# A change to a kernel

A Trainium2 kernel in raw Bass. Each change is traced through the code before it is run; then its result is given, and at the end why.

## The inputs

From the reference program:

~~~python
D_MODEL = 1024
BATCH = 1
SEQ = 256
DEPTH = 2
HEAD_DIM = 64
N_MIX_HEADS = D_MODEL // HEAD_DIM
CONV_WIDTH = D_MODEL // 4
CONV_GROUPS = CONV_WIDTH // HEAD_DIM
RET_HEADS = (N_MIX_HEADS - CONV_GROUPS) // 2
MOBA_HEADS = N_MIX_HEADS - CONV_GROUPS - RET_HEADS
RET_WIDTH = RET_HEADS * HEAD_DIM
MOBA_WIDTH = MOBA_HEADS * HEAD_DIM
IN_COLS = 4 * RET_WIDTH + 3 * MOBA_WIDTH + 3 * CONV_WIDTH
CONV_K = 3
RET_CHUNK = 128
MOBA_BLOCK = 256
MOBA_TOPK = 3
MOBA_Q_CHUNK = 16
REL_BUCKETS = 32
REL_MAX_DIST = 128
ROPE_BASE = 10000.0
D_FF = 256 * ((8 * D_MODEL // 3 + 255) // 256)
DN_ALPHA = (2.0 * DEPTH) ** 0.25
DN_BETA = (8.0 * DEPTH) ** -0.25
LN_EPS = 1e-5
F32 = jnp.float32
CTX_LEN = 256
GRID_W = 64
N_Q_HEADS = 8
N_KV_HEADS = 2
GQA_GROUP = N_Q_HEADS // N_KV_HEADS
Q_WIDTH = N_Q_HEADS * HEAD_DIM
KV_WIDTH = N_KV_HEADS * HEAD_DIM
CONV_WIDTH_2 = D_MODEL - Q_WIDTH
CONV_KERNEL = 31
IN_COLS_2 = Q_WIDTH + 2 * KV_WIDTH + 2 * CONV_WIDTH_2
Q_BLOCK = 128
def setup_inputs(seed=0):
    out = dict(first_inputs(seed))
    for name, value in second_inputs(seed + 1).items():
        if name != "x":
            out[name + "_2"] = value
    return out
def setup_inputs(seed=0):
    import zlib
    import numpy as np
    out = dict(_drawn_inputs(seed))
    spreads = {}
    factors = {'rel_bias': 3.522,
     'q_gain_2': 8.0,
     'k_gain_2': 8.0,
     'conv_b_2': 3.861,
     'ln_g_2': 4.602,
     'ln_b_2': 5.14,
     'beta_attn_2': 5.265,
     'beta_conv_2': 5.383,
     'final_g_2': 2.825}
    for name, (base, spread) in spreads.items():
        noise = np.random.default_rng([zlib.crc32(name.encode()), seed]).standard_normal(out[name].shape)
        drawn = base * np.exp(spread * noise) if base else spread * noise
        out[name] = __import__('jax').numpy.asarray(drawn.astype(out[name].dtype))
    for name, factor in factors.items():
        out[name] = (out[name] * factor).astype(out[name].dtype)
    return out
~~~

## The kernel

This version passes the check below. Parts that the changes do not touch are left out, as marked.

~~~python
from contextlib import ExitStack
import concourse.bass as bass
import numpy as np
from concourse import mybir
F32 = mybir.dt.float32
I32 = mybir.dt.int32
U32 = mybir.dt.uint32
ALU = mybir.AluOpType
ACT = mybir.ActivationFunctionType
AX = mybir.AxisListType.X
P = 128
D = 1024
# ... lines 13 to 17 left out
RET_H, MOBA_H = 6, 6
# ... lines 19 to 21 left out
FT = FF // P
# ... lines 23 to 32 left out
EH, EK, TOPK = 8, 128, 16
PICKS = EH * TOPK
N_EXP = EK * EK
LOW = -3.0e38
RING = 8
# ... lines 38 to 72 left out
class Count:
    def __init__(self):
        self.n, self.reg, self.per = 0, 0, 0
# ... lines 76 to 78 left out
    def value(self):
        return self.n if self.per == 0 else self.n + self.reg * self.per
    def enter(self, reg, per):
        self.reg, self.per, self.start = reg, per, self.n
    def leave(self, rounds):
        assert self.n - self.start == self.per, (self.n - self.start, self.per)
        self.n = self.start + self.per * rounds
        self.per = 0
def program(nc, A, out):
    with ExitStack() as ctx:
# ... lines 89 to 97 left out
        row_landed = [sem(f"row_landed{i}") for i in range(RING)]
# ... lines 99 to 134 left out
        catT_ready = sem("catT_ready")
# ... lines 136 to 143 left out
        conv_done = sem("conv_done")
# ... lines 145 to 150 left out
        dots_ready = sem("dots_ready")
        gelu_ready = sem("gelu_ready")
# ... lines 153 to 156 left out
        rel_dram = nc.dram_tensor("rel_dram", (MOBA_H, 2 * S - 1), F32, kind="Internal")
        bias_dram = nc.dram_tensor("bias_dram", (P, MOBA_H * 3 * P), F32, kind="Internal").ap()
# ... lines 159 to 171 left out
        ROWS = sbuf("ROWS", [P, RING, D])
        H = sbuf("H", [P, TT, D])
        ACC = sbuf("ACC", [P, TT, D])
        PROD = sbuf("PROD", [P, D])
        IDX = sbuf("IDX", [P, TT, PICKS], I32)
        IDXS = sbuf("IDXS", [P, 2, RING2], I32)
        WGT = sbuf("WGT", [P, TT, PICKS])
        DOT = sbuf("DOT", [P, TT, PICKS])
# ... lines 180 to 184 left out
        COEF = sbuf("COEF", [P, TT, PICKS])
# ... lines 186 to 223 left out
        BESIDE = (lambda k: ROWS[:, k, :], row_landed, RING)
        ALONE = (lambda k: W[:, k // 4, (k % 4) * D:(k % 4 + 1) * D], row_landed2, RING2)
        def gather_rows(pool, ring, table, src, n0, n=PICKS):
            slot, landed, size = ring
            with pool.Fori(0, n // (2 * size)) as e:
                for half in range(2):
                    pool.wait_ge(rows_used, e * 2 * size + n0 + half * size + 1)
                    nc.gpsimd.tensor_copy(IDXS[:, half, 0:size], src(e * 2 + half)).then_inc(idx_copied, 1)
                    for k in range(size):
                        pool.wait_ge(rows_used, e * 2 * size + n0 + half * size + k + 1)
                        pool.sem_inc(gather_issued, 1)
                        if k == 0:
                            pool.wait_ge(idx_copied, e * 2 + n0 // size + half + 1)
                            pool.sem_inc(gather_issued, 1)
                        nc.gpsimd.indirect_dma_start(
                            slot(k), None, tables[table], bass.IndirectOffsetOnAxis(IDXS[:, half, k:k + 1], 0),
                        ).then_inc(landed[k], 16)
        def dot_step(dve, ring, h, k, n, before):
            slot, landed, size = ring
            dve.wait_ge(landed[k], (n + before) * 16 + 16)
            nc.vector.tensor_tensor_reduce(slot(k), slot(k), h, 1.0, 0.0, ALU.mult, ALU.add,
                                           DOTS[:, k:k + 1]).then_inc(rows_used, 1)
        def dots_out(dve, ring, dots, n, link):
            size = ring[2]
            dve.wait_ge(rows_used, n * size + 2 * size)
            link(nc.vector.tensor_copy(dots, DOTS[:, 0:size]))
        def dot_round(dve, ring, h, dots, n, before, link):
            for k in range(ring[2]):
                dot_step(dve, ring, h, k, n, before)
            dots_out(dve, ring, dots, n, link)
        def sum_round(dve, ring, acc, coef, n, before):
            slot, landed, size = ring
            for k in range(size):
                dve.wait_ge(landed[k], (n + before) * 16 + 16)
                dve.wait_ge(rows_used, n * size + size + k)
                nc.vector.scalar_tensor_tensor(acc, slot(k), coef(k), acc, ALU.mult, ALU.add).then_inc(rows_used, 1)
# ... lines 260 to 296 left out
        with ExitStack() as ph:
            SCR = sbuf("SCR", [16, P], at=ph)
            SCS = sbuf("SCS", [16, P], at=ph)
            REL = sbuf("REL", [REL_BUCKETS + 1, MOBA_H], at=ph)
            BUCK = sbuf("BUCK", [REL_BUCKETS + 1, 2 * S - 1], at=ph)
            RELT = sbuf("RELT", [MOBA_H, 2 * S - 1], at=ph)
            HANK = sbuf("HANK", [P, MOBA_H, 3 * P], at=ph)
            BIAS = sbuf("BIASS", [P, MOBA_H, 3 * P], at=ph)
            with nc.Block() as block:
                groups = Groups()
                @block.tensor
                def _(pe):
# ... lines 309 to 317 left out
                    nc.tensor.matmul(PS[0:MOBA_H, b, 0:2 * S - 1], REL[:], BUCK[:], start=True,
# ... lines 319 to 322 left out
                    for h in range(MOBA_H):
# ... lines 324 to 338 left out
                def _(act):
# ... lines 340 to 342 left out
                    nc.scalar.copy(RELT[:], PS[0:MOBA_H, 1, 0:2 * S - 1]).then_inc(act_step, 1)
# ... lines 344 to 346 left out
                    for h in range(MOBA_H):
                        for first, n, o in ((P, P, 0), (0, 2 * P, P)):
                            src = bass.AP(rel_dram, h * (2 * S - 1) + first, [[1, P], [1, n]])
                            act.dma_start(HANK[:, h, o:o + n], src).then_inc(late_rows_loaded, 16)
                    mod_act(act, groups, 0)
                    for h in range(MOBA_H):
                        act.wait_ge(groups_done, groups.of("bias", h))
                        nc.scalar.copy(BIAS[:, h, :], PS[:, groups.at["bias", h, "bank"], 0:3 * P]).then_inc(score_read, 1)
                    act.wait_ge(score_read, MOBA_H)
# ... lines 356 to 371 left out
        def stream_buffers(ph, latent):
# ... lines 373 to 375 left out
            B["T1"] = PROD[:, 0:TT * 320].rearrange("p (t n) -> p t n", t=TT)
# ... lines 377 to 404 left out
            B["J"] = sbuf("J", [P, 2, PICKS], U32, at=ph)
            B["JF"] = sbuf("JF", [P, 2, PICKS], at=ph)
            B["EI"] = sbuf("EI", [P, 2 + TT, PICKS], at=ph)
# ... lines 408 to 414 left out
        def stream_pe(pe, groups, B, latent):
# ... lines 416 to 500 left out
            transposes(pe, banks, groups, "yT", lambda t, k: B["Y"][:, t, k * P:(k + 1) * P], 4, catT_ready, 0)
            pe.wait_ge(catT_ready, 2)
            for half in range(2):
# ... lines 504 to 514 left out
                if half == 0:
                    pe.wait_ge(merged_ready, 2)
                    transposes(pe, banks, groups, "oT", lambda t, k: B["O"][:, t, k * P:(k + 1) * P], 4, catT_ready, 2)
                    pe.wait_ge(catT_ready, 4)
# ... lines 519 to 583 left out
        def stream_act(act, groups, B, l, latent):
# ... lines 585 to 644 left out
            for name, k0, beta in (("yT", 4, TAPS2 + 2), ("oT", 0, TAPS2 + 1)):
                for j in range(2):
# ... lines 647 to 650 left out
                    ins.then_inc(catT_ready, 1)
# ... lines 652 to 679 left out
        def stream_dve(dve, link, groups, B, SRC, l, latent):
# ... lines 681 to 691 left out
            def sum_squares(src, width, n=TT):
                i = cur["stat"] % 2
                for t in range(n):
                    ins = nc.vector.tensor_tensor_reduce(PROD[:, 0:width], src(t), src(t), 1.0, 0.0, ALU.mult,
# ... lines 696 to 748 left out
            if latent:
                for h in range(KVH):
                    nc.vector.tensor_copy(B["KT"][:, h, 0:S], KTC[:].rearrange("p l h s -> p (l h) s")[:, bass.ds(l * KVH + h, 1), :].rearrange("p o s -> p (o s)"))
                link(nc.vector.tensor_copy(B["V"][:, 0:TT, :], VC[:].rearrange("p l t n -> p l (t n)")[:, bass.ds(l, 1), :].rearrange("p o n -> p (o n)").rearrange("p (t n) -> p t n", t=TT)))
            dve.sem_inc(rot_ready, 1)
# ... lines 754 to 915 left out
        with ExitStack() as ph:
            PROJ = sbuf("PROJ1", [P, TT, QKV1], at=ph)
            DEC = sbuf("DEC", [P, RET_H, 3 * P], at=ph)
            BIAS = sbuf("BIAS", [P, MOBA_H, 3 * P], at=ph)
            PP = sbuf("PP", [P, 4 * 3 * P], at=ph)
            CF = sbuf("CF", [P, 6 * S], at=ph)
# ... lines 922 to 925 left out
            NM = sbuf("NM1", [P, 2 * MOBA_H], at=ph)
            SUM = sbuf("SUM1", [P, 2, 2 * MOBA_H], at=ph)
# ... lines 928 to 941 left out
            APAD = CF[:, 0:4 * (S + 2)].rearrange("p (i j s) -> p i j s", i=2, j=2)
            HC = PP[:, 0:1024].rearrange("p (i j s) -> p i j s", i=2, j=2)
            HG = [PP[:, 1024:1536].rearrange("p (j s) -> p j s", j=2), PROJ[:, 0, 2048:2560].rearrange("p (j s) -> p j s", j=2)]
            PAIRS = FT // 2
# ... lines 946 to 949 left out
            V_ROUNDS = PICKS // RING
            with nc.Fori(0, L) as l:
                with nc.Block() as block:
                    groups = Groups()
                    taken = {}
                    @block.tensor
                    def _(pe):
# ... lines 957 to 985 left out
                        for h in range(RET_H + 1):
                            if h < RET_H:
# ... lines 988 to 1003 left out
                        for i in range(MOBA_H + 2):
                            if i < MOBA_H:
# ... lines 1006 to 1011 left out
                            if 1 <= i <= MOBA_H:
# ... lines 1013 to 1030 left out
                        transposes(pe, banks, groups, "yT", lambda t, k: YR[:, t, k * P:(k + 1) * P], 3, catT_ready, 0)
                        pe.wait_ge(merged_ready, 2)
                        transposes(pe, banks, groups, "oT", lambda t, k: YM[:, t, k * P:(k + 1) * P], 3, catT_ready, 2)
                        pe.wait_ge(catT_ready, 4)
# ... lines 1035 to 1076 left out
                        with pe.Fori(0, (PAIRS - 3) // 2) as it:
                            for i in (2, 3):
                                up(i, i % 2, it * 2)
                                down(i - 1, (i - 1) % 2, it * 2)
                        taken["per"] = groups.n - at_loop
                        groups.n += taken["per"] * ((PAIRS - 3) // 2 - 1)
                        up(PAIRS - 1, 0, 0)
                        down(PAIRS - 2, 1, 0)
                        down(PAIRS - 1, 0, 0, last=True)
                    @block.sync
                    def _(sp):
# ... lines 1088 to 1094 left out
                            load(c)
                        sp.dma_start(DEC[:].rearrange("p h n -> p (h n)"), A["decay"]).then_inc(consts_loaded, 16)
                        sp.dma_start(BIAS[:].rearrange("p h n -> p (h n)"), bias_dram).then_inc(consts_loaded, 16)
                        for c in range(4, 10):
                            sp.wait_ge(groups_done, groups.of(*last[c - 4]))
                            load(c)
                        up_v = A["w_up"].rearrange("l (k p) (h f n) -> l f h p k n", p=P, h=2, n=2 * P)[l]
                        down_v = A["w_down"].rearrange("l (f j p) n -> l f p j n", p=P, j=2)[l]
                        def load_up(i, r):
                            for half in range(2):
                                sp.dma_start(wslot(r, DK, 512)[:, :, half * 2 * P:(half + 1) * 2 * P], up_v[i, half]
                                             ).then_inc(up_loaded[r], 16)
                        def load_down(i, r):
                            sp.dma_start(wslot(2 + r, 2, D), down_v[i]).then_inc(down_loaded[r], 16)
                        sp.wait_ge(groups_done, groups.of("u", 3))
                        load_down(0, 0)
                        sp.wait_ge(groups_done, groups.of("u", 5))
                        load_down(1, 1)
                        sp.wait_ge(groups_done, groups.of("ms", MOBA_H - 1))
                        for i, name in enumerate(("ln1_g", "ln1_b")):
                            sp.dma_start(PROJ[:, i, 0:D], A[name].rearrange("(o l) n -> l o n", o=1)[l].to_broadcast([P, D])
                                         ).then_inc(late_rows_loaded, 16)
                        sp.wait_ge(groups_done, groups.of("mix", 0, 1))
                        load_up(0, 0)
                        sp.wait_ge(groups_done, groups.of("mix", 1, 1))
                        load_up(1, 1)
                        for i, name in enumerate(("ln2_g", "ln2_b")):
                            sp.dma_start(PROJ[:, i, D:2 * D], A[name].rearrange("(o l) n -> l o n", o=1)[l].to_broadcast([P, D])
                                         ).then_inc(rows_loaded, 16)
                        per = taken["per"]
                        sp.wait_ge(groups_done, groups.of("up", 0, 1))
                        load_up(2, 0)
                        sp.wait_ge(groups_done, groups.of("down", 0))
                        load_down(2, 0)
                        with sp.Fori(0, (PAIRS - 3) // 2) as it:
                            sp.wait_ge(groups_done, it * per + groups.of("up", 1, 1))
                            load_up(it * 2 + 3, 1)
                            sp.wait_ge(groups_done, it * per + groups.of("down", 1))
                            load_down(it * 2 + 3, 1)
                            sp.wait_ge(groups_done, it * per + groups.of("up", 2, 1))
                            load_up(it * 2 + 4, 0)
                            sp.wait_ge(groups_done, it * per + groups.of("down", 2))
                            load_down(it * 2 + 4, 0)
                        sp.wait_ge(rows_used, RING + 2 * PICKS)
                        sp.dma_start(cs_dram[l], PROD[:]).then_inc(stored, 16)
                        sp.wait_ge(stored, 16)
                    @block.scalar
                    def _(act):
                        def bank(*name):
                            act.wait_ge(groups_done, groups.of(*name))
                            return groups.at[name + ("bank",)]
                        for j in range(DK // 2):
                            b = bank("xT", j)
                            nc.scalar.copy(XT[:, 2 * j:2 * j + 2, :].rearrange("p k s -> p (k s)"), PS[:, b, :]).then_inc(xT_ready, 1)
                        for c, (o, n) in enumerate(PROJ_CH):
                            for t in range(TT):
                                b = bank("proj", c, t)
                                nc.scalar.copy(PROJ[:, t, o:o + n], PS[:, b, 0:n]).then_inc(proj_ready, 1)
                        for j in range(6):
                            b = bank("u", j)
                            nc.scalar.copy(CONV[:, j, :], PS[:, b, 0:S]).then_inc(conv_in_ready, 1)
                        act.wait_ge(proj_ready, TT * NPC)
                        nc.scalar.activation(PROJ[:, :, RG:RG + RW], PROJ[:, :, RG:RG + RW], ACT.Silu).then_inc(silu_ready, 1)
                        act.wait_ge(rot_ready, 1)
                        for j in range(3):
                            b = bank("mqk", j)
                            nc.scalar.copy(MT(2 * j), PS[:, b, 0:S])
                            nc.scalar.copy(MT(2 * j + 1), PS[:, b, S:2 * S]).then_inc(qkT_ready, 1)
                        for j in range(3):
                            b = bank("rqk", j)
                            nc.scalar.copy(RT[:, 2 * j:2 * j + 2, :].rearrange("p k s -> p (k s)"), PS[:, b, :]).then_inc(qkT_ready, 1)
                        root(act, TT * RET_H, 0, 1.0 / HD, 0)
                        for i in range(MOBA_H):
                            act.wait_ge(max_ready, i + 1)
                            nc.scalar.activation(PR[:, i % 2, 0:P], PR[:, i % 2, 0:P], ACT.Exp, bias=NM[:, 2 * i:2 * i + 1],
                                                 accum_out=SUM[:, 0, i:i + 1])
                            nc.scalar.activation(PR[:, i % 2, P:3 * P], PR[:, i % 2, P:3 * P], ACT.Exp, bias=NM[:, 2 * i + 1:2 * i + 2],
                                                 accum_out=SUM[:, 0, MOBA_H + i:MOBA_H + i + 1]).then_inc(probs_ready, 1)
                        for name, k0 in (("yT", 0), ("oT", 3)):
                            for j in range(2):
                                b = bank(name, j)
                                n = 2 - j
                                nc.scalar.copy(CT[:, k0 + 2 * j:k0 + 2 * j + n, :].rearrange("p k s -> p (k s)"), PS[:, b, 0:n * S]).then_inc(catT_ready, 1)
                        act.wait_ge(dots_ready, 1)
                        nc.scalar.activation(DOT[:, 0, :], DOT[:, 0, :], ACT.Gelu).then_inc(gelu_ready, 1)
                        root(act, TT, 1, 1.0, 0)
                        for j in range(DK // 2):
                            b = bank("x1T", j)
                            nc.scalar.copy(XT[:, 2 * j:2 * j + 2, :].rearrange("p k s -> p (k s)"), PS[:, b, :]).then_inc(xT_ready, 1)
                        per = taken["per"]
                        def hidden(i, r, lap, glap):
                            act.wait_ge(groups_done, groups.of("up", i, 0) + glap)
                            if i >= 2:
                                act.wait_ge(conv_done, i + lap)
                            nc.scalar.copy(APAD[:, r, :, 2:2 + S], PS[:, 2 * r, :].rearrange("p (j s) -> p j s", j=2)).then_inc(up_read, 1)
                            act.wait_ge(conv_done, i + 2 + lap)
                            nc.scalar.activation(HC[:, r], HC[:, r], ACT.Gelu).then_inc(gelu_done, 1)
                        act.wait_ge(conv_done, 1)
                        hidden(0, 0, 0, 0)
                        hidden(1, 1, 0, 0)
                        with act.Fori(0, (PAIRS - 3) // 2) as it:
                            hidden(2, 0, it * 2, it * per)
                            hidden(3, 1, it * 2, it * per)
                        hidden(PAIRS - 1, 0, 0, 0)
                        root(act, TT, 2, 1.0, 0)
                    @block.vector
                    def _(dve):
                        link = dve_chain(dve)
                        dve.sem_inc(rows_used, RING)
                        link(nc.vector.tensor_copy(PROD[:], H[:].rearrange("p t d -> p (t d)")[:, bass.ts(l, D)]))
                        link(nc.vector.tensor_copy(COEF[:, 1, :], WGT[:].rearrange("p t d -> p (t d)")[:, bass.ts(l, PICKS)]))
                        nc.vector.tensor_scalar(ALPHAI[:], ident, ALPHA, None, ALU.mult)
                        link(nc.vector.memset(GP[:, :, 0:2], 0.0))
# ... lines 1208 to 1214 stand in the diff
                        link.count.leave(EARLY)
                        taken["dots"] = EARLY * RING
                        def dots(n):
                            for _ in range(n):
                                e, k = divmod(taken["dots"], RING)
                                dot_step(dve, BESIDE, PROD[:], k, e, before)
                                if k == RING - 1:
                                    dots_out(dve, BESIDE, DOT[:, 0, e * RING:(e + 1) * RING], e, link)
                                taken["dots"] += 1
                        dve.wait_ge(proj_ready, TT * NPC)
                        cos, sin = (angles(c).to_broadcast([P, TT, 12, 32]) for c in (C_COS1, C_SIN1))
                        qk = PROJ[:, :, 0:2 * RW].rearrange("p t (h d) -> p t h d", h=12)
                        qr = QROT.rearrange("p t (h d) -> p t h d", h=12)
                        for half, (f1, f2, op) in enumerate(((cos, sin, ALU.subtract), (sin, cos, ALU.add))):
                            nc.vector.tensor_tensor(T1, qk[:, :, :, 0:32], f1, ALU.mult)
                            link(nc.vector.tensor_tensor(T2, qk[:, :, :, 32:64], f2, ALU.mult))
                            ins = nc.vector.tensor_tensor(qr[:, :, :, half * 32:half * 32 + 32], T1, T2, op)
                            if half == 0:
                                link(ins)
                        ins.then_inc(rot_ready, 1)
                        dve.wait_ge(conv_in_ready, 6)
                        dve.wait_ge(rot_ready, 1)
                        link(nc.vector.tensor_tensor(GP[:, :, 2:2 + S], CONV[:, 2:4, :], CONV[:, 4:6, :], ALU.mult))
                        for k in range(3):
                            for j in range(2):
                                tap = COLS[:, 3 * FT + 2 * k + j:3 * FT + 2 * k + j + 1]
                                if k == 0:
                                    ins = nc.vector.tensor_scalar(CT[:, 6 + j, :], GP[:, j, 0:S], tap, None, ALU.mult)
                                else:
                                    ins = nc.vector.scalar_tensor_tensor(CT[:, 6 + j, :], GP[:, j, k:k + S], tap, CT[:, 6 + j, :], ALU.mult, ALU.add)
                            link(ins)
                        nc.vector.tensor_tensor(CT[:, 6:8, :], CT[:, 6:8, :], CONV[:, 0:2, :], ALU.mult).then_inc(conv_ready, 1)
                        dve.wait_ge(consts_loaded, 32)
                        for h in range(RET_H):
                            dve.wait_ge(groups_done, groups.of("rs", h))
                            if h >= 2:
# ... lines 1251 to 1257 stand in the diff
                        def spread(ap):
                            return ap.rearrange("p (t h o) -> p t h o", t=TT, o=1).to_broadcast([P, TT, RET_H, HD])
                        raw = PS[:, 4:6, 0:RW].rearrange("p t (h d) -> p t h d", h=RET_H)
                        yr = YR.rearrange("p t (h d) -> p t h d", h=RET_H)
                        link(nc.vector.tensor_reduce(NM[:, 0:12].rearrange("p (t h) -> p t h", t=TT), raw, AX, ALU.add))
                        link(nc.vector.tensor_scalar(NM[:, 0:12], NM[:, 0:12], 1.0 / HD, None, ALU.mult))
                        link(nc.vector.tensor_tensor(yr, raw, spread(NM[:, 0:12]), ALU.subtract))
                        link(nc.vector.tensor_tensor(SQ, YR, YR, ALU.mult))
                        nc.vector.tensor_reduce(st[:, 0, 0:12].rearrange("p (t h) -> p t h", t=TT),
                                                SQ.rearrange("p t (h d) -> p t h d", h=RET_H), AX, ALU.add).then_inc(stat_ready, 1)
                        def scores(i):
                            dve.wait_ge(groups_done, groups.of("ms", i))
                            if i >= 2:
                                dve.wait_ge(groups_done, groups.of("pT", i - 2))
                            ins = nc.vector.scalar_tensor_tensor(PR[:, i % 2, :], PS[:, groups.at["ms", i, "bank"], 0:3 * P], HD ** -0.5,
                                                                 BIAS[:, i, :], ALU.mult, ALU.add)
                            ins.then_inc(act_in_ready, 1)
                            dve.wait_ge(act_in_ready, i + 1)
                            nc.vector.tensor_reduce(NM[:, 2 * i:2 * i + 1], PR[:, i % 2, 0:P], AX, ALU.max, negate=True)
                            nc.vector.tensor_reduce(NM[:, 2 * i + 1:2 * i + 2], PR[:, i % 2, P:3 * P], AX, ALU.max, negate=True
                                                    ).then_inc(max_ready, 1)
                        scores(0)
                        dve.wait_ge(root_ready, 1)
                        link(nc.vector.reciprocal(ri[:, 0, 0:12], rt[:, 0, 0:12]))
                        link(nc.vector.tensor_tensor(yr, yr, spread(ri[:, 0, 0:12]), ALU.mult))
                        dve.wait_ge(silu_ready, 1)
                        nc.vector.tensor_tensor(YR, YR, PROJ[:, :, RG:RG + RW], ALU.mult).then_inc(merged_ready, 1)
                        for i in range(MOBA_H):
                            if i + 1 < MOBA_H:
                                scores(i + 1)
                            dve.wait_ge(groups_done, groups.of("pT", i))
# ... lines 1289 to 1302 stand in the diff
                                cols = slice(c * 512, (c + 1) * 512)
                                nc.vector.scalar_tensor_tensor(X[:, t, cols], X[:, t, cols], ALPHA, PS[:, groups.at["mix", c, t, "bank"], :],
                                                               ALU.mult, ALU.add).then_inc(mix_read, 1)
                        dve.wait_ge(mix_read, 4)
                        def norm(halves, i, rows):
                            for t in range(TT):
                                nc.vector.bn_stats(BN[:, t, 0:6], halves(t, 0))
                                link(nc.vector.bn_stats(BN[:, t, 6:12], halves(t, 1)))
                                link(nc.vector.bn_aggr(BN[:, t, 12:14], BN[:, t, 0:12]))
                            nc.vector.tensor_copy(st[:, i % 2, 0:TT], BN[:, :, 13]).then_inc(stat_ready, 1)
                            dve.wait_ge(root_ready, i + 1)
                            link(nc.vector.reciprocal(ri[:, i % 2, 0:TT], rt[:, i % 2, 0:TT]))
                            for t in range(TT):
                                for n in range(2):
                                    ins = nc.vector.tensor_scalar(X[:, t, n * 512:(n + 1) * 512], halves(t, n), BN[:, t, 12:13],
                                                                  ri[:, i % 2, t:t + 1], ALU.subtract, ALU.mult)
                            link(ins)
                            link(nc.vector.tensor_tensor(X[:], X[:], PROJ[:, 0:1, rows:rows + D].to_broadcast([P, TT, D]), ALU.mult))
# ... lines 1321 to 1332 stand in the diff
                                for j in range(2):
                                    c = k * FT + j
                                    tap = COLS[:, 2 * i + c:2 * i + c + 1] if pair is None else COLS[:, bass.ds(pair * 2 + c, 1)]
                                    if k == 0:
                                        ins = nc.vector.tensor_scalar(HC[:, r, j, :], APAD[:, r, j, 0:S], tap, None, ALU.mult)
                                    else:
                                        ins = nc.vector.scalar_tensor_tensor(HC[:, r, j, :], APAD[:, r, j, k:k + S], tap, HC[:, r, j, :], ALU.mult, ALU.add)
                                if k < 2:
# ... lines 1341 to 1349 stand in the diff
                                down_before = groups.of("down", 0) if i == 2 else groups.of("down", 1)
                                if i == PAIRS - 1:
                                    down_before = groups.of("down", 2) + per * ((PAIRS - 3) // 2 - 1)
# ... lines 1353 to 1366 stand in the diff
                    @block.gpsimd
                    def _(pool):
                        idx = IDX[:].rearrange("p t n -> p (t n)")
                        for i, table in enumerate(("peer_u_2", "peer_v_2")):
                            gather_rows(pool, BESIDE, table, lambda e: idx[:, bass.ds(l * PICKS + e * RING, RING)], i * PICKS)
                phase_end()
        AR = ROWS[:].rearrange("p k d -> p (k d)")
        KX = AR[:, 0:2 * D].rearrange("p (t d) -> p t d", t=TT)
        KS = AR[:, 2 * D:4 * D].rearrange("p (t d) -> p t d", t=TT)
        KGATE = AR[:, 4 * D:5 * D]
        KVS = AR[:, 5 * D:5 * D + TT * 2 * KVW].rearrange("p (t n) -> p t n", t=TT)
        KD = AR[:, 6 * D:6 * D + TT * 2 * KVW].rearrange("p (t h c d) -> p t h c d", t=TT, h=KVH, c=2)
        KW = CT
        def keys_pe(pe, banks, groups, B):
            pe.wait_ge(keys_loaded, 16 * 6)
            b = banks.take(cols_ready, 2)
            nc.tensor.transpose(PS[:, b, 0:16], B["MODR"][:], ident[0:16, 0:16]).then_inc(groups_done, groups.mark("kcols"))
            groups.at["kcols", "bank"] = b
            pe.wait_ge(norm_ready, 2 * TT)
            transposes(pe, banks, groups, "kxT", lambda t, k: KS[:, t, k * P:(k + 1) * P], DK, xT_ready, 8)
            pe.wait_ge(xT_ready, 12)
            for t in range(TT):
                b = banks.take(proj_ready, 4 + t + 1)
                matmul_rows(pe, b, (0, 2 * KVW), lambda k: XT[:, k, t * P:(t + 1) * P], lambda k: KW[:, k, :], DK).then_inc(
                    groups_done, groups.mark("kproj", t))
                groups.at["kproj", t, "bank"] = b
            pe.wait_ge(rot_ready, 2)
            transposes(pe, banks, groups, "kT", lambda t, k: KD[:, t, k].rearrange("p c d -> p (c d)"), KVH, qkT_ready, 3)
        def keys_sp(sp, B):
            sp.wait_ge(picks_ready, 2 * TT)
            for dst, src in ((KX, cx_dram.rearrange("p (t d) -> p t d", t=TT)), (KS, cs_dram.rearrange("t p d -> p t d")),
                             (KGATE, mod_dram[0, 1:2, 5 * D:6 * D].to_broadcast([P, D])),
                             (B["GAIN"][:, 1, :], A["k_gain_2"][1:2, :].to_broadcast([P, HD])),
                             (B["MODR"][:], mod_dram[1, 1:2, 0:2 * D].rearrange("o (k p) -> (o k) p", p=P)),
                             (KW[:], wview("w_in_2", 1)[:, :, QW:QKV2])):
                sp.dma_start(dst, src).then_inc(keys_loaded, 16)
        def keys_act(act, groups, B):
            root(act, TT, 7, 1.0 / D, 1)
            act.wait_ge(cols_ready, 2)
            for j in range(DK // 2):
                act.wait_ge(groups_done, groups.of("kxT", j))
                for k in range(2):
                    ins = nc.scalar.activation(XT[:, 2 * j + k, :], PS[:, groups.at["kxT", j, "bank"], k * S:(k + 1) * S], ACT.Identity,
                                               bias=B["MODC"][:, 2 * j + k:2 * j + k + 1], scale=B["MODC"][:, 8 + 2 * j + k:9 + 2 * j + k])
                ins.then_inc(xT_ready, 1)
            for t in range(TT):
                act.wait_ge(groups_done, groups.of("kproj", t))
                nc.scalar.copy(KVS[:, t, :], PS[:, groups.at["kproj", t, "bank"], 0:2 * KVW]).then_inc(proj_ready, 1)
            root(act, TT * KVH, 8, 1.0 / HD, 1)
            act.wait_ge(groups_done, groups.of("kT", 0))
            nc.scalar.copy(KTC[:, 1], PS[:, groups.at["kT", 0, "bank"], :].rearrange("p (k s) -> p k s", k=KVH)).then_inc(qkT_ready, 1)
        def keys_dve(dve, link, groups, B, statistic, inverse, step):
            k4 = KVS[:, :, 0:KVW].rearrange("p t (h d) -> p t h d", h=KVH)
            if step == 0:
                dve.wait_ge(keys_loaded, 16 * 6)
                link(nc.vector.tensor_tensor(KS, KS, KGATE.rearrange("p (o d) -> p o d", o=1).to_broadcast([P, TT, D]), ALU.mult))
                link(nc.vector.tensor_tensor(KX, KX, KS, ALU.add))
                for t in range(TT):
                    ins = nc.vector.tensor_tensor_reduce(PROD[:], KX[:, t, :], KX[:, t, :], 1.0, 0.0, ALU.mult, ALU.add, st[:, 1, t:t + 1])
                    if t == 0:
                        link(ins)
                statistic(ins)
            elif step == 1:
                r = inverse(7, TT)
                for t in range(TT):
                    nc.vector.tensor_scalar(KS[:, t, :], KX[:, t, :], r[:, t:t + 1], None, ALU.mult).then_inc(norm_ready, 1)
                dve.wait_ge(groups_done, groups.of("kcols"))
                b = groups.at["kcols", "bank"]
                nc.vector.tensor_copy(B["MODC"][:, 0:8], PS[:, b, 0:8])
                nc.vector.tensor_scalar(B["MODC"][:, 8:16], PS[:, b, 8:16], 1.0, None, ALU.add).then_inc(cols_ready, 1)
            elif step == 2:
                dve.wait_ge(proj_ready, 4 + TT)
                nc.vector.tensor_copy(VC[:, 1], KVS[:, :, KVW:2 * KVW])
                sq = PROD[:, 0:TT * KVW].rearrange("p (t h d) -> p t h d", t=TT, h=KVH)
                link(nc.vector.tensor_tensor(sq, k4, k4, ALU.mult))
                statistic(nc.vector.tensor_reduce(st[:, 0, 0:4].rearrange("p (t h) -> p t h", t=TT), sq, AX, ALU.add))
            else:
                r = inverse(8, TT * KVH)
                link(nc.vector.tensor_tensor(k4, k4, r[:, 0:4].rearrange("p (t h o) -> p t h o", t=TT, o=1).to_broadcast([P, TT, KVH, HD]), ALU.mult))
                for c in range(2):
                    ins = nc.vector.tensor_tensor(KD[:, :, :, c, :], k4, B["GAIN"][:, 1:2, :].rearrange("p (t o) d -> p t o d", t=1).to_broadcast([P, TT, KVH, HD]), ALU.mult)
                ins.then_inc(rot_ready, 1)
        with ExitStack() as ph:
            B = stream_buffers(ph, True)
            for l in range(L):
                with nc.Block() as block:
# ... lines 1453 to 1466 left out
                    def _(act):
                        stream_act(act, groups, B, l, True)
                        for t in range(TT):
# ... lines 1470 to 1472 left out
                            act.wait_ge(dots_ready, t + 1)
                            nc.scalar.activation(DOT[:, t, :], DOT[:, t, :], ACT.Gelu).then_inc(gelu_ready, 1)
                    @block.vector
                    def _(dve):
                        link = dve_chain(dve)
                        search_keys, search_pairs, softmax_tail, statistic, inverse = stream_dve(dve, link, groups, B, X, l, True)
                        dve.sem_inc(rows_used, RING2)
                        rounds = PICKS // RING2
                        before = l * 2 * TT * rounds
# ... lines 1482 to 1485 left out
                        def dot_rounds(t, first, n):
                            with dve.Fori(first, first + n) as e:
                                link.count.enter(e - first, 1)
                                dot_round(dve, ALONE, H[:, t, :], DOT[:, t, bass.ts(e, RING2)], e + 2 * t * rounds, before, link)
                            link.count.leave(n)
                        def sum_rounds(t, first, n):
                            with dve.Fori(first, first + n) as e:
                                sum_round(dve, ALONE, ACC[:, t, :], lambda k: COEF[:, t, bass.ds(e * RING2 + k, 1)], e + (2 * t + 1) * rounds, before)
                        def coefficients(t):
                            dve.sem_inc(dots_ready, 1)
                            softmax_tail(t)
                            dve.wait_ge(gelu_ready, t + 1)
                            link(nc.vector.tensor_tensor(COEF[:, t, :], DOT[:, t, :], WGT[:, t, :], ALU.mult))
                        def onto_stream(t):
                            dve.wait_ge(rows_used, RING2 + 2 * (t + 1) * PICKS)
# ... lines 1501 to 1526 left out
                    def _(pool):
                        stream_pool(pool, groups, B)
                        pool.wait_ge(groups_done, groups.of("pq", TT - 1, 1))
                        half = PICKS // 2
                        for t in range(TT):
                            for i in range(2):
                                pool.wait_ge(picks_ready, 2 * t + i + 1)
                                gather_rows(pool, ALONE, "peer_u_2", lambda e: IDX[:, t, bass.ds(e * RING2 + i * half, RING2)],
                                            2 * t * PICKS + i * half, half)
                            gather_rows(pool, ALONE, "peer_v_2", lambda e: IDX[:, t, bass.ds(e * RING2, RING2)], (2 * t + 1) * PICKS)
# ... lines 1537 to 1562 left out
def constants():
# ... lines 1564 to 1588 left out
    decay = np.zeros((P, RET_H, 3 * P), np.float32)
    for h in range(RET_H):
# ... lines 1591 to 1595 left out
    return {"consts": c, "buckets": buckets, "decay": decay.reshape(P, RET_H * 3 * P)}
# ... lines 1597 to 1614 left out
~~~

## The check

Each version is built for the chip and then run in the instruction-level simulator with its race detector on. The run must end, and the outputs must be finite and agree with the reference within bounds. A version can fail by a data race, a semaphore race, a deadlock, NaN or inf, wrong values, a read of memory that it has not written, or a refusal by the build. The simulator fills memory that was never written with NaN and refuses most reads of bytes that still belong to an earlier tile. The race detector takes semaphore waits and drains, with what follows from them, as order. Queue order serves between TensorE's matmuls and transposes, except in the row-tile case below; on another engine it does not order a compute instruction's write after an earlier compute instruction's read, whatever the distance. It also counts as data races, when nothing orders them, two engines on one PSUM bank and 32-partition quadrant, reads included; two matmuls from different row tiles of one tiling mode into one bank and quadrant; and two Pool instructions in which different Q7 cores both read or both write the same 16 partitions, the cores being counted from each operand's start partition. A wait on an engine's compute instruction covers its earlier compute instructions. Most reads of SBUF or PSUM bytes last written under another tensor's name are refused, padding included.

## Change 1, to the kernel above

~~~diff
--- before.py
+++ after.py
@@ -1208,7 +1208,7 @@
                         dve.wait_ge(groups_done, groups.of("cols"))
                         nc.vector.tensor_copy(COLS[:], PS[:, 0, 0:3 * FT + 6]).then_inc(cols_ready, 1)
                         before = l * 2 * V_ROUNDS
-                        EARLY, MID = 6, 6
+                        EARLY, PER_HEAD, LATE = 4, 4, 3
                         with dve.Fori(0, EARLY) as e:
                             link.count.enter(e, 1)
                             dot_round(dve, BESIDE, PROD[:], DOT[:, 0, bass.ts(e, RING)], e, before, link)
@@ -1251,7 +1251,7 @@
                                 dve.wait_ge(groups_done, groups.of("rpv", h - 2))
                             nc.vector.tensor_tensor(PT[:, h % 2, :], PS[:, groups.at["rs", h, "bank"], 0:3 * P], DEC[:, h, :], ALU.mult
                                                     ).then_inc(ret_ready, 1)
-                            dots(MID * RING // 2 // RET_H)
+                            dots(PER_HEAD)
                         dve.wait_ge(groups_done, groups.of("rpv", RET_H - 1))
                         def heads(ap):
                             return ap.rearrange("p t (h d) -> p (t h) d", h=RET_H)
@@ -1289,14 +1289,13 @@
                             if i >= 2:
                                 dve.wait_ge(groups_done, groups.of("pv", i - 2))
                             nc.vector.tensor_copy(PT[:, i % 2, :], PS[:, groups.at["pT", i, "bank"], 0:3 * P]).then_inc(probsT_ready, 1)
-                            dots(MID * RING // 2 // MOBA_H)
+                            dots(PER_HEAD)
                         link(nc.vector.reciprocal(SUM[:, 1, :], SUM[:, 0, :]))
                         dve.wait_ge(groups_done, groups.of("pv", MOBA_H - 1))
                         nc.vector.tensor_tensor(YM.rearrange("p t (h d) -> p t h d", h=MOBA_H),
                                                 PS[:, 6:8, 0:MW].rearrange("p t (h d) -> p t h d", h=MOBA_H),
                                                 spread(SUM[:, 1, :]), ALU.mult).then_inc(merged_ready, 1)
-                        dots(PICKS - taken["dots"])
-                        dve.sem_inc(dots_ready, 1)
+                        dots(LATE * RING)
                         for c in range(2):
                             for t in range(TT):
                                 dve.wait_ge(groups_done, groups.of("mix", c, t))
@@ -1321,12 +1320,19 @@
                             nc.vector.tensor_tensor(X[:], X[:], PROJ[:, 1:2, rows:rows + D].to_broadcast([P, TT, D]), ALU.add).then_inc(h_ready, 1)
                         dve.wait_ge(late_rows_loaded, 32)
                         norm(lambda t, n: X[:, t, n * 512:(n + 1) * 512], 1, 0)
+                        dots(PICKS - taken["dots"])
+                        dve.sem_inc(dots_ready, 1)
                         dve.wait_ge(gelu_ready, 1)
                         link(nc.vector.tensor_tensor(COEF[:, 0, :], DOT[:, 0, :], COEF[:, 1, :], ALU.mult))
                         link(nc.vector.memset(PROD[:], 0.0))
                         dve.wait_ge(catT_ready, 4)
                         nc.vector.memset(APAD[:, :, :, 0:2], 0.0).then_inc(conv_done, 1)
                         per = taken["per"]
+                        def sum_rows(m):
+                            sum_round(dve, BESIDE, PROD[:], lambda k: COEF[:, 0, m * RING + k:m * RING + k + 1] if isinstance(m, int)
+                                      else COEF[:, 0, bass.ds(m * RING + k, 1)], m + V_ROUNDS, before)
+                        for m in range(1):
+                            sum_rows(m)
                         def hidden(i, r, pair, lap, glap, rounds, n8):
                             dve.wait_ge(up_read, i + 1 + lap)
                             for k in range(3):
@@ -1341,9 +1347,7 @@
                                     link(ins)
                             ins.then_inc(conv_done, 1)
                             for v in range(rounds):
-                                m = n8 + v
-                                sum_round(dve, BESIDE, PROD[:], lambda k: COEF[:, 0, m * RING + k:m * RING + k + 1] if isinstance(m, int)
-                                          else COEF[:, 0, bass.ds(m * RING + k, 1)], m + V_ROUNDS, before)
+                                sum_rows(n8 + v)
                             dve.wait_ge(gelu_done, i + 1 + lap)
                             dve.wait_ge(groups_done, groups.of("up", i, 1) + glap)
                             if i >= 2:
@@ -1353,14 +1357,14 @@
                                 dve.wait_ge(groups_done, down_before + glap)
                             nc.vector.tensor_tensor(HG[r], HC[:, r], PS[:, 2 * r + 1, :].rearrange("p (j s) -> p j s", j=2), ALU.mult
                                                     ).then_inc(hidden_ready, 1)
-                        hidden(0, 0, None, 0, 0, 1, 0)
-                        hidden(1, 1, None, 0, 0, 1, 1)
+                        hidden(0, 0, None, 0, 0, 1, 1)
+                        hidden(1, 1, None, 0, 0, 1, 2)
                         with dve.Fori(0, (PAIRS - 3) // 2) as it:
                             link.count.enter(it, 4)
-                            hidden(2, 0, it * 2 + 2, it * 2, it * per, 2, it * 3 + 2)
-                            hidden(3, 1, it * 2 + 3, it * 2, it * per, 1, it * 3 + 4)
+                            hidden(2, 0, it * 2 + 2, it * 2, it * per, 2, it * 3 + 3)
+                            hidden(3, 1, it * 2 + 3, it * 2, it * per, 1, it * 3 + 5)
                         link.count.leave((PAIRS - 3) // 2)
-                        hidden(PAIRS - 1, 0, None, 0, 0, 2, 14)
+                        hidden(PAIRS - 1, 0, None, 0, 0, 1, 15)
                         dve.wait_ge(groups_done, groups.of("down", PAIRS - 1))
                         dve.wait_ge(rows_loaded, 32)
                         norm(lambda t, n: PS[:, 4 + 2 * t + n, :], 2, D)
~~~

### Trace

1. Hunks in the diff's order.
- Hunk 1: `EARLY, MID = 6, 6` becomes `EARLY, PER_HEAD, LATE = 4, 4, 3`. It sets the trip count of the first dot loop, touching DOTS, DOT, the ROWS slots, `row_landed` and `rows_used`.
- Hunk 2: `dots(PER_HEAD)` in the RET_H loop.
- Hunk 3: `dots(PER_HEAD)` in the MOBA_H loop. `dots(LATE * RING)` replaces the remainder, and `dve.sem_inc(dots_ready, 1)` is removed before the mix.
- Hunk 4: after `norm(..., 1, 0)` come the remaining dots and `dve.sem_inc(dots_ready, 1)`. `sum_rows` is defined, and round 0 runs before `hidden(0, ...)`; it touches PROD, COEF, ROWS and `rows_used`.
- Hunk 5: the body of `hidden` calls `sum_rows(n8 + v)`.
- Hunk 6: the round numbers of the `hidden` calls shift by one, and the last call drops from two rounds to one.

2. Hunk 1, counts. PICKS = 8 * 16 = 128 and RING = 8, so one table takes 16 rounds. The Fori runs e = 0..3, and `taken["dots"] = EARLY * RING` = 32. Does the link count agree? `link.count.enter(e, 1)` expects one link per trip, `dots_out` makes that one, and `link.count.leave(EARLY)` multiplies by the same 4. The count agrees.

3. Hunk 2. Six calls of `dots(4)` go from 32 to 56. First call: taken = 32 gives e, k = 4, 0, then k = 1, 2, 3. Second call: k = 4..7, and at k = 7 `dots_out` copies DOTS to `DOT[:, 0, 32:40]`. The sixth call ends at k = 7 of e = 6. The old value was 6 * 8 // 2 // 6 = 4 per head as well, so the pace is the same from a lower start.

4. Do the waits of a dot step hold in mid-row? For e = 4, k = 0: `dve.wait_ge(landed[k], (n + before) * 16 + 16)` asks for the fifth landing in slot 0 (l = 0). The pool issues that one after `rows_used` reaches 32 + 0 + 1 = 33. DVE starts with `dve.sem_inc(rows_used, RING)` = 8 and adds 32 over four rounds, which makes 40. The pool is not starved. `dots_out` for n = 4 waits for 4 * 8 + 16 = 48 = 8 + 40, which the fifth round reaches. DOTS is overwritten in the next round only after the link on the copy. The printed lines close this.

5. Hunk 3, counts. Six more calls of 4 take taken from 56 to 80. `dots(LATE * RING)` adds 24, to 104, ending on k = 7 of e = 12. In hunk 4 `dots(PICKS - taken["dots"])` = 24 runs rounds 13, 14 and 15 and ends at 128. Every DOT column is filled exactly once.

6. PROD is the dot operand throughout. Does anything write it between the old and new positions of the last dots? The mix lines write X; `norm` writes BN, st, ri and X. `nc.vector.memset(PROD[:], 0.0)` still comes after the dots. PROD is intact on the printed lines.

7. Hunk 4 moves an increment, so its waiter has to be followed. `dots_ready` is waited on in the scalar block: `act.wait_ge(dots_ready, 1)`, then the Gelu on `DOT[:, 0, :]` with `gelu_ready`, then `root(act, TT, 1, 1.0, 0)`. These ACT lines are not in the diff. The only printed increment of `dots_ready` in this block is the moved one, now after `norm(lambda ..., 1, 0)` on DVE.

8. Can DVE get through `norm(..., 1, 0)` before ACT passes that wait? With i = 1, `norm` runs bn_stats and bn_aggr for both t, then `nc.vector.tensor_copy(st[:, i % 2, 0:TT], BN[:, :, 13]).then_inc(stat_ready, 1)`, then `dve.wait_ge(root_ready, i + 1)`, which is `root_ready` >= 2. The roots in this block are three calls in ACT's stream: `root(act, TT * RET_H, 0, ...)`, `root(act, TT, 1, ...)` and `root(act, TT, 2, ...)`. The first stands before the exponentials and serves DVE's earlier `dve.wait_ge(root_ready, 1)`. The second unit must come from the root with index 1, which stands after `act.wait_ge(dots_ready, 1)`. The body of `root` is left out, but its calls take `act` and DVE's waits count index plus one.

9. Trip l = 0 by hand. ACT: xT, proj, u, silu, mqk, rqk, root 0 (`root_ready` = 1), six pairs of Exp, four catT copies, then it stops at `dots_ready` >= 1 with the value 0. DVE: dots up to 104, four mix writes with `mix_read` = 4, then norm 1 up to `stat_ready` = 2, then it stops at `root_ready` >= 2 with the value 1. DVE's next increments lie behind that wait, and `dots_ready` is among them. ACT's root 1 lies behind its wait. The Trainium skill's architecture page says each engine has its own instruction stream and program counter and they meet only through semaphores, so nothing lets ACT step past a pending wait to the root.

10. Could another engine break the cycle? The printed gpsimd block only gathers and increments `gather_issued` and `idx_copied`; its next rounds need `rows_used` from the same stopped DVE. The printed sync lines increment load semaphores and `stored`. PE's lines in this block are partly left out, but it has no printed part in `dots_ready` or `root_ready`. In the old order DVE raised `dots_ready` before the mix, so ACT ran the Gelu and reached root 1 in time. The cycle is closed: ACT waits for DVE's `dots_ready`, and DVE waits for ACT's `root_ready`.

11. Hunks 4 to 6, the sum rounds, briefly. FF = 256 * 11 = 2816, FT = 22, PAIRS = 11, so the Fori makes 4 trips. Rounds: 0 before the hiddens; 1 and 2; then it*3+3, +4, +5, that is 3..5 for it = 0, 6..8 for it = 1 and 12..14 for it = 3; then 15. That is 16 in all. `link.count.enter(it, 4)` still fits two links from each `hidden`. COEF and PROD are linked before round 0. The numbering is sound but not reached.

12. Does a race or refusal come before the stop? The moved dot steps keep their landing waits and link waits, introduce no PSUM operand and no new operand form, and all new names are Python constants or a local function. Nothing printed suggests a build refusal, unless the builder itself reports the cycle, which falls under the same letter.

13. Weighing: the one fault found is the circular wait between `act.wait_ge(dots_ready, 1)` and `dve.wait_ge(root_ready, 2)`, met in the first layer on every schedule. The left-out body of `root` is the only reservation. The forecast is that the run stops in a deadlock.

Verdict before the run: it deadlocks (chance of passing: 3 in 100).

### Result

The version deadlocked.

~~~text
DeadlockException: Deadlock detected!
simulate(): machine quiescent with 19 timeline(s) still parked — deadlock:
  core 0 I-13687: parked on SemWait { wait: SyncWait { sync_type: semaphore, id: 135, ant_name: Some("groups_done"), wait_mode: sem_ge_imm, wait_value: Some(73), wait_reg: None }, receive_overhead_ns: 0 }
  core 0 I-13767: parked on SemWait { wait: SyncWait { sync_type: semaphore, id: 181, ant_name: Some("rows_used"), wait_mode: sem_ge_reg, wait_value: None, wait_reg: Some("Pool_tmp_4403") }, receive_overhead_ns: 8 }
  core 0 I-2624: parked on SemWait { wait: SyncWait { sync_type: semaphore, id: 166, ant_name: Some("h_ready"), wait_mode: sem_ge_imm, wait_value: Some(1), wait_reg: None }, receive_overhead_ns: 12 }
  core 0 I-3190: parked on SemWait { wait: SyncWait { sync_type: semaphore, id: 182, ant_name: Some("dots_ready"), wait_mode: sem_ge_imm, wait_value: Some(1), wait_reg: None }, receive_overhead_ns: 8 }
[cut]
~~~

## Trying a fix

Steps 7 to 9 found it: ACT's wait for `dots_ready` 1, printed at I-3190, stands before root 1, while DVE needs `root_ready` 2 first. `h_ready` 1 at I-2624 is DVE's `norm` unfinished. The message's end is cut. Moving ACT's Gelu behind the x1T copies keeps the late dots.

~~~diff
--- before.py
+++ after.py
@@ -1176,10 +1176,10 @@
                                 n = 2 - j
                                 nc.scalar.copy(CT[:, k0 + 2 * j:k0 + 2 * j + n, :].rearrange("p k s -> p (k s)"), PS[:, b, 0:n * S]).then_inc(catT_ready, 1)
-                        act.wait_ge(dots_ready, 1)
-                        nc.scalar.activation(DOT[:, 0, :], DOT[:, 0, :], ACT.Gelu).then_inc(gelu_ready, 1)
                         root(act, TT, 1, 1.0, 0)
                         for j in range(DK // 2):
                             b = bank("x1T", j)
                             nc.scalar.copy(XT[:, 2 * j:2 * j + 2, :].rearrange("p k s -> p (k s)"), PS[:, b, :]).then_inc(xT_ready, 1)
+                        act.wait_ge(dots_ready, 1)
+                        nc.scalar.activation(DOT[:, 0, :], DOT[:, 0, :], ACT.Gelu).then_inc(gelu_ready, 1)
                         per = taken["per"]
                         def hidden(i, r, lap, glap):
~~~

ACT now supplies `root_ready` 2 before it waits for the dots. DVE then finishes `norm`, raises `h_ready`, runs rounds 13 to 15 and raises `dots_ready`. The x1T transposes likely need only `h_ready` and banks already read. All semaphore counts stay equal, and the sum rounds number 0 to 15. The remaining risk is a left-out PE wait or an ordering that the old Gelu position supplied; it looks small. Chance of passing: 88 in 100.

The patched version passed the check.

The run confirms that the patched version ends, with outputs in bounds and no reported race; it was not run on a chip. The patch cures the fault by moving ACT's wait for `dots_ready` behind root 1, and the late dots stay. It gives up some freedom: the Gelu, and so DVE's `gelu_ready` wait, now follow the x1T copies, where a place directly behind root 1 would also break the cycle. What the x1T transposes need was guessed at left-out PE lines.

## Why change 1 failed

The rule comes from the code's semaphore waits: an increment may not stand behind a wait whose own supply stands, on the other engine, behind the wait for that increment. Before the change, DVE raised `dots_ready` ahead of the mix and of `norm`, so ACT's in-order stream always reached root 1.

A chip would hang too (not run): the Trainium skill's page on hangs lists an unsatisfiable set of semaphore waits as a cause, and ACT and DVE each run their own stream in order.

The trace in hindsight. The forecast was right. Steps 7 to 9 decided it, by setting the moved increment against the ACT order and DVE's `root_ready` wait of 2. One false step, number 10: "only gathers and increments `gather_issued` and `idx_copied`". The code also has `.then_inc(landed[k], 16)` on each gather; this leaves the cycle closed, since neither semaphore in it is `landed`. The recounted numbers hold: 32, 56, 80, 104 and 128 dots, PAIRS = 11, four trips, sixteen sum rounds. Steps 8 and 9 rested on the left-out body of `root`, a doubt step 13 states; the deadlock and the pass of the patched version, which changes only ACT's order, bear them out. The same pass shows that the sum-round numbering of step 11, not reached before, is sound. The doubt in step 12 is settled: the build went through and the simulator stopped.

To carry over. When a semaphore increment is moved later on one engine, list what the waiting engine does after that wait, and check that nothing between the increment's old and new place needs any of it.
